# A change to a kernel

A Trainium2 kernel in raw Bass. Each change is traced through the code before it is run; then its result is given, and at the end why.

## The inputs

From the reference program:

~~~python
D_MODEL = 1024
BATCH = 1
SEQ = 256
DEPTH = 1
N_MIXERS = 4
EPS = 1e-6
CONV_WIDTH = 31
HGRN_EXPAND = 128
HGRN_HEADS = D_MODEL // HGRN_EXPAND
HGRN_CHUNK = 64
POOL_WINDOWS = (2, 4, 8, 16)
POOL_GROUPS = len(POOL_WINDOWS)
POOL_DIM = D_MODEL // POOL_GROUPS
SB_HEADS = 16
SB_HEAD_DIM = D_MODEL // SB_HEADS
SB_BLOCK = 128
MOE_GROUPS = 4
MOE_EXPERTS_PER_GROUP = 8
MOE_EXPERTS = MOE_GROUPS * MOE_EXPERTS_PER_GROUP
MOE_TOP_K = 2
MOE_HIDDEN = D_MODEL // 2
MOE_BLOCK = 128
DEPTH_2 = 2
N_A = DEPTH_2 // 2
N_B = DEPTH_2 - N_A
H_A = 16
NOPE_A = 64
ROPE_A = 32
V_A = 64
Q_LORA = 768
KV_LORA = 256
WIDTH_A = H_A * V_A
QBLOCK = 128
H_B = 16
HD_B = 64
WIDTH_B = H_B * HD_B
MOBA_BLOCK = 256
MOBA_TOPK = 3
QCHUNK = 8
THETA = 10000.0
LN_EPS = 1e-5
RMS_EPS = 1e-6
ALPHA = (2 * DEPTH_2) ** 0.25
BETA = (8 * DEPTH_2) ** (-0.25)
_drawn_inputs = setup_inputs
def setup_inputs(seed=0):
    out = dict(first_inputs(seed))
    for name, value in second_inputs(seed + 1).items():
        if name != "x":
            out[name + "_2"] = value
    return out
def setup_inputs(seed=0):
    import zlib
    import numpy as np
    out = dict(_drawn_inputs(seed))
    spreads = {}
    factors = {'ada_b': 3.007,
     'norm_mix_g': 5.403,
     'conv_b_in': 8.0,
     'conv_b_dw': 7.356,
     'conv_ln_g': 4.909,
     'conv_ln_b': 6.692,
     'moe_b_rg': 8.0,
     'moe_b_re': 8.0,
     'mla_q_norm_2': 8.0,
     'mla_kv_norm_2': 8.0}
    for name, (base, spread) in spreads.items():
        noise = np.random.default_rng([zlib.crc32(name.encode()), seed]).standard_normal(out[name].shape)
        drawn = base * np.exp(spread * noise) if base else spread * noise
        out[name] = __import__('jax').numpy.asarray(drawn.astype(out[name].dtype))
    for name, factor in factors.items():
        out[name] = (out[name] * factor).astype(out[name].dtype)
    return out
~~~

## The kernel

This version passes the check below. Parts that the changes do not touch are left out, as marked.

~~~python
from contextlib import ExitStack
import numpy as np
import concourse.bass as bass
from concourse import mybir
ALU = mybir.AluOpType
ACT = mybir.ActivationFunctionType
F32 = mybir.dt.float32
I32 = mybir.dt.int32
AX = mybir.AxisListType
P = 128
T = 256
NT = T // P
D = 1024
KD = D // P
TAPS = 31
EXPERTS = 32
GROUPS = 4
PER_GROUP = EXPERTS // GROUPS
CHOICES = GROUPS + EXPERTS
HIDDEN = 512
KF = HIDDEN // P
SLOTS_A = 2 * T
WIN = 64
# ... lines 24 to 29 left out
HEADS = 16
NOPE, ROPE = 64, 32
QK = NOPE + ROPE
HD = 64
KQ = 768 // P
KKV = 256 // P
SCALE_A = QK ** -0.5
# ... lines 37 to 42 left out
PEELED = EXPERTS - LOOPS * BODY
# ... lines 44 to 46 left out
SUMS = 3
LAST = KD - 1
PE_ORDER = (0, 1, 2, 3, 4, LAST, 5, 6)
DIAGS = 8
# ... lines 51 to 57 stand in the diff
R_STRICT, R_IOTA = 0, P
R_IOTA32 = R_IOTA
R_IOTA2 = P + SLOTS_A
R_COLS = 2 * P + SLOTS_A
A_MASK, A_COS, A_SIN = 0, T, 2 * T
A_COLS = 3 * T
# ... lines 64 to 73 left out
def two_blocks(nc, A, out):
    with ExitStack() as ctx:
        def sb(name, shape, dt=F32):
            return ctx.enter_context(nc.sbuf_tensor(name, shape, dt))
        sems = {}
        def sem(name):
            if name not in sems:
                sems[name] = ctx.enter_context(nc.semaphore(name))
            return sems[name]
        R0 = RING * SLOT
        R = R0 + KD * T
# ... lines 85 to 91 left out
        ps = [ctx.enter_context(nc.psum_tensor(f"bank{i}", [P, 512], F32)) for i in range(8)]
# ... lines 93 to 137 left out
        cq = area(R, KQ + KKV, T)
# ... lines 139 to 144 left out
        raw = area(R + 6144, 4, 2 * T)
        prob = area(R + 8192, 4, 3 * P)
        prob_t = area(R + 9728, 4, 3 * P)
        ac = arena[:, R + 11264:R + 11264 + A_COLS]
# ... lines 149 to 157 left out
        x_rows = area(R, NT, D)
        affine = area((RING_C + 1) * SLOT, 4, D)
        stats = area(R + 12312, NT, 20)
        def slot(s, k=KD, n=512):
            return arena[:, s * SLOT:s * SLOT + k * n].rearrange("p (k n) -> p k n", k=k)
        use, fills, reads = {}, [0] * 8, [0] * 8
        def plan(name, b, readers=1, counted=1):
            use[name] = (b, fills[b], reads[b], reads[b] + readers)
            fills[b] += counted
            reads[b] += readers
# ... lines 168 to 180 left out
        plan("mean1", 4, readers=0)
# ... lines 182 to 184 left out
        for g, banks in enumerate(((2, 3), (4, 7), (0, 0))):
            for t in range(NT):
                plan(("tok", t, g), banks[t], counted=int(t == 1 or g < 2), readers=0)
# ... lines 188 to 194 left out
        for j in range(KD):
            plan(("first", j), 1 + j % 7)
        for half in range(2):
# ... lines 198 to 200 left out
        for n in range(4):
            plan(("acc", n), 4 + n, readers=2, counted=0)
        plan("ms3", 5)
        for j in range(KQ + KKV):
            plan(("cq", j), j % 4)
# ... lines 206 to 208 left out
        for j in range(KD):
            plan(("gate", 0, j), j % 4)
        for t in range(NT):
# ... lines 212 to 220 stand in the diff
                    for j in range(KD):
                        plan(("raw", n, j), (j + 2) % 4, readers=2)
                    for w in range(KD if n else NT):
# ... lines 224 to 226 left out
            if layer == 0:
                for t in range(NT):
                    for half in range(2):
                        plan(("rows", t, half), 6 + half)
            for i in range(HEADS):
# ... lines 232 to 238 left out
            for t in range(NT):
                for half in range(2):
                    if layer == 0:
                        plan(("back", t, half), 4 + 2 * t + half, readers=4)
        def may_fill(pe, name):
            b, _, before, _ = use[name]
            if before:
                pe.wait_ge(sem(f"bank{b}_read"), before)
            return ps[b]
        def filled(eng, name):
            b, n, _, _ = use[name]
            eng.wait_ge(sem(f"bank{b}_full"), n + 1)
            return ps[b]
        def full(name):
            return sem(f"bank{use[name][0]}_full")
        def read(name):
            return sem(f"bank{use[name][0]}_read")
        def moved(eng, name):
            b, _, _, after = use[name]
            eng.wait_ge(sem(f"bank{b}_read"), after)
        def partly_moved(eng, name, n):
            b, _, before, _ = use[name]
# ... lines 261 to 271 left out
        def chunk(name, s, parts, last):
            chunks.append((name, s, parts, last))
        order = [("ada", i) for i in range(4)] + [("glu", i) for i in range(4)] \
            + [("ada", i) for i in range(4, 10)] + [("proj1", 0), ("proj1", 1), ("ada", 10), ("ada", 11)]
        for i, (kind, n) in enumerate(order):
# ... lines 277 to 279 left out
            elif kind == "glu":
# ... lines 281 to 301 left out
        for kind, w in (("kv", A["w_kv"]), ("in", A["w_in_b"])):
            for n in range(4):
                s = next_c()
                if n < 2:
                    last = ("raw", int(kind == "in"), 4 * n + 3)
                else:
                    last = ("v2", 1, n - 2) if kind == "kv" else ("gate", 1, 4 * n - 5)
# ... lines 309 to 321 left out
        def arrived(eng, name):
            eng.wait_ge(sem(f"slot{place[name]}"), landed[name])
            return place[name]
# ... lines 325 to 338 left out
        def _(sp):
            def load(i):
                _, s, parts, _ = chunks[i]
                for dst, src in parts:
                    sp.dma_start(dst, src).then_inc(sem(f"slot{s}"), 16)
# ... lines 344 to 346 left out
            for i in range(CHUNKS_A):
                if i >= RING:
                    filled(sp, chunks[i - RING][3])
                if chunks[i][0] in (("ada", 3), ("glu", 0)):
# ... lines 351 to 355 left out
                    sp.dma_start(arena[:, s * SLOT + half:(s + 1) * SLOT], src[:, half:SLOT]) \
                        .then_inc(sem(f"slot{s}"), 16)
                else:
                    load(i)
            def load_matrix(e, b, m):
                s = 3 * b + m
                src = expert_w[m][bass.ds(e, 1)].rearrange("e p n -> p (e n)")
                sp.dma_start(whole(s), src).then_inc(sem(f"slot{s}"), 16)
# ... lines 364 to 382 left out
            last, b = EXPERTS - 1, PEELED - 1
            sp.wait_ge(gu_full, last - BODY + 1)
            half = SLOT // 2
            for lo in (0, half):
                for m in range(2):
                    s = 3 * b + m
                    src = expert_w[m][last:last + 1].rearrange("e p n -> p (e n)")
                    sp.dma_start(arena[:, s * SLOT + lo:s * SLOT + lo + half], src[:, lo:lo + half]) \
                        .then_inc(sem(f"slot{s}" if lo else f"last_upper{m}"), 16)
            sp.wait_ge(y_full, last - BODY)
# ... lines 393 to 426 left out
        def _(pool):
# ... lines 428 to 468 left out
            def first_window(e):
# ... lines 470 to 472 left out
                for t in range(NT):
                    ins = pool.tensor_scalar(weighted[e][:, t, :], rc[:, R_IOTA2:R_IOTA2 + P], own[:, e, t:t + 1],
                                             own[:, e, NT + t:NT + t + 1], ALU.is_equal, ALU.mult)
                ins.then_inc(win_ready, 1)
# ... lines 477 to 498 left out
            def add_squares(ready, base, first, n):
                for k in range(1, n):
# ... lines 501 to 503 left out
                    pool.tensor_tensor(sq2[:, first, :], sq2[:, first, :], sq2[:, first + k, :], ALU.add) \
# ... lines 505 to 507 left out
            add_squares("squared5", 0, 0, KQ)
            add_squares("squared5", KQ, KQ, KKV)
            pool.wait_ge(sem("krope_ready"), 1)
# ... lines 511 to 520 stand in the diff
                pool.tensor_scalar(prob[:, b, 0:P], prob[:, b, 0:P], srec[:, b, 0:1], 0.0, ALU.mult, ALU.add)
# ... lines 522 to 527 stand in the diff
                    partly_moved(pool, ("raw", n, j), 1)
                    if n == j == 0:
                        pool.wait_ge(sem("moba_in"), 16)
                    pool.tensor_tensor(raw_b[:, j, :], raw_b[:, j, :], ac[:, A_COS:A_COS + T], ALU.mult) \
# ... lines 532 to 536 left out
            for i in range(2):
                for t in range(NT):
                    if i:
                        pool.wait_ge(sem("rows_scaled"), t + 1)
                    pool.tensor_tensor(x_rows[:, t, :], x_rows[:, t, :], affine[:, i, :], ALU.add if i else ALU.mult) \
                        .then_inc(sem("rows_shifted" if i else "rows_scaled"), 1)
            for i in range(HEADS):
                scale_probs(HEADS + i)
            for t in range(NT):
                x = x_rows[:, t, SPLIT:D]
# ... lines 547 to 554 left out
        def _(act):
# ... lines 556 to 566 left out
            def ada_row(i, at, n):
                bank = filled(act, ("ada", i))
                act.activation(rows_of(i)[:, at * P:(at + n) * P], bank[:, 0:n * P], ACT.Copy) \
# ... lines 570 to 586 left out
            def convolved(j):
                act.wait_ge(sem("sums_used"), j + 1)
                bank = ps[use[("conv", j)][0]]
                act.activation(y[:, j, :], bank[:, 0:T], ACT.Copy).then_inc(read(("conv", j)), 1)
            made = [0]
            def products(j, first, last):
                moved(act, ("glu_a", j))
                for i in range(first, min(last, POOL_TAPS[j])):
# ... lines 595 to 616 left out
            act.activation(y[:, LAST, :], bank[:, 0:T], ACT.Copy).then_inc(read("late"), 1)
# ... lines 618 to 630 left out
            def tok_bank(eng, t, g):
                lo, hi = TOK_GROUPS[g]
# ... lines 633 to 643 left out
            for g in range(3):
                lo, hi = TOK_GROUPS[g]
# ... lines 646 to 654 left out
            for j in range(KD):
                name = ("first", j)
# ... lines 657 to 667 left out
            def move_turned(full_sem, n, b, done):
                act.wait_ge(full_sem, n)
                act.activation(turned_e[b], T_BANK[:, :], ACT.Copy).then_inc(done, 1)
# ... lines 671 to 695 left out
            for j in range(KD):
                partly_moved(act, ("acc", j // 2), j % 2 + 1)
                act.activation(x_raw[:, j, :], xT[:, j, :], ACT.Copy, scale=col("final_g", j)).then_inc(sem("x_raw"), 1)
            for j in range(KD):
                act.activation(sq2[:, j, :], xT[:, j, :], ACT.Square).then_inc(sem("squared3"), 1)
            act.dma_start(ac, A["k_mla"]).then_inc(sem("mla_in"), 16)
            act.dma_start(arena[:, R + 12352:R + 12352 + KD * ROPE], A["w_rope"][0]).then_inc(sem("wrope_in"), 16)
            norm_std("ms3", D, eps6)
            for j in range(KQ + KKV):
                moved(act, ("cq", j))
                act.activation(sq2[:, j, :], cq[:, j, :], ACT.Square).then_inc(sem("squared5"), 1)
            def latent_std(i, name):
                act.wait_ge(sem("latent_var"), i + 1)
                act.activation(std2, ps[use[name][0]][:, T:2 * T], ACT.Sqrt).then_inc(read(name), 1)
# ... lines 710 to 713 left out
            act.activation(raw[NOPE:QK, 3, 0:T], bank[NOPE:QK, 0:T], ACT.Copy).then_inc(read("krope"), 1)
# ... lines 715 to 718 left out
            for t in range(NT):
                name = ("v1", t, 0)
                bank = filled(act, name)
                act.activation(v[:, t, 0:512], bank[:, :], ACT.Copy).then_inc(read(name), 1)
            for g in range(HEADS // 4):
                name = ("kn", g)
# ... lines 725 to 742 stand in the diff
                            moved(act, ("s", layer, i))
                            act.activation(prob[:, b, 0:P], prob[:, b, 0:P], ACT.Exp, bias=smin[:, b, 0:1],
                                           scale=-1.0, accum_out=ssum[:, b, 0:1]).then_inc(sem("exp_done"), 1)
                            act.activation(prob[:, b, P:3 * P], prob[:, b, P:3 * P], ACT.Exp,
                                           bias=smin[:, b, 1:2], scale=-1.0, accum_out=ssum[:, b, 1:2]) \
                                .then_inc(sem("exp_done"), 1)
                    if n:
                        for i in (2 * n - 2, 2 * n - 1):
                            name = ("pt", layer, i)
                            bank = filled(act, name)
                            if i >= 4:
                                filled(act, ("o", layer, (i - 4) // 2))
                            act.activation(prob_t[:, i % 4, :], bank[:, 0:3 * P], ACT.Copy).then_inc(read(name), 1)
# ... lines 756 to 769 left out
            act.dma_start(ac[:, A_COS:A_COS + B_COLS], A["k_moba"]).then_inc(sem("moba_in"), 16)
            out_norm(0)
            for n in range(2):
                for j in range(KD):
                    name = ("raw", n, j)
# ... lines 775 to 777 left out
                    act.activation(raw_b[:, j, :], bank[:, 0:T], ACT.Copy).then_inc(read(name), 1)
                for w in range(KD if n else NT):
# ... lines 780 to 783 left out
                    else:
                        act.activation(v[:, w, 0:512], bank[:, :], ACT.Copy).then_inc(read(name), 1)
# ... lines 786 to 788 left out
        def _(pe):
            pe.sem_inc(t_full, C_T)
            pe.wait_ge(sem("consts_in"), 16)
            def total(name, src, tiles, ready):
                bank = may_fill(pe, name)
                for k in range(tiles):
                    ready(k)
                    mm = pe.matmul(bank[:, 0:T], ones, src[:, k, :], start=(k == 0), stop=(k == tiles - 1))
                mm.then_inc(full(name), 1)
            def project(name, w, lo, m, rhs, k0=0, n=T, at=0, part=0, tiles=KD, done=True, ready=None):
                bank = ps[use[name][0]]
                for k in range(tiles):
                    if ready:
                        ready(k)
                    mm = pe.matmul(bank[part:part + m, at:at + n], w[:, k, lo:lo + m], rhs[:, k0 + k, :],
                                   start=(k == 0), stop=(k == tiles - 1))
                if done:
                    mm.then_inc(full(name), 1)
            def ada(first, n):
                pe.wait_ge(sem("c_ready"), 1)
                bank = may_fill(pe, ("ada", first))
                if n == 2:
                    ws = [slot(arrived(pe, ("ada", first + i))) for i in range(n)]
# ... lines 812 to 816 left out
                    mm.then_inc(full(("ada", first)), 1)
# ... lines 818 to 831 left out
                mm.then_inc(full(("ada", first)), 1)
            def ada_columns(first, at, n, to):
# ... lines 834 to 838 left out
                mm.then_inc(full(("mod", first)), 1)
            for b in range(4, 8):
                pe.matmul(ps[b][:, 0:T], ones, consts[:, 0:T], start=True, stop=True).then_inc(sem("primed"), 1)
# ... lines 842 to 893 left out
            def add_to_mean(first, last):
# ... lines 895 to 899 left out
                if last == KD:
                    mm.then_inc(full("mean1"), 1)
# ... lines 902 to 919 left out
            def token_major(g):
                lo, hi = TOK_GROUPS[g]
                for t in range(NT):
# ... lines 923 to 928 left out
                    if g < 2 or t == 1:
                        mm.then_inc(full(("tok", t, g)), 1)
            def logits(first, last):
# ... lines 932 to 936 left out
                if last == KD:
                    mm.then_inc(full("logit_rows"), 1)
# ... lines 939 to 948 left out
            pe.matmul(bank[0:1, 0:CHOICES], ones[0:1, 0:1], brow[0:1, :], start=False, stop=True) \
                .then_inc(full("shift_row"), 1)
# ... lines 951 to 953 left out
            pe.matmul(bank[:, 0:CHOICES], ones[0:1, :], shift_row, start=True, stop=True).then_inc(full("shift_all"), 1)
# ... lines 955 to 965 left out
            mm.then_inc(full("logit"), 1)
# ... lines 967 to 977 left out
            pe.matmul(bank[:, 64:96], ones, picked[:, 1, :], start=False, stop=True).then_inc(full("rank"), 1)
            for j in range(KD):
# ... lines 980 to 987 left out
                mm.then_inc(full(name), 1)
            def gather(half):
                for j in range(KD):
# ... lines 991 to 996 left out
                    mm.then_inc(full(name), 1)
# ... lines 998 to 1006 left out
            def turn(b):
                for t in range(NT):
                    lo = KF * WIN + t * P
# ... lines 1010 to 1029 left out
            def begin(e, b, uses, first=False):
                if not first:
                    pe.wait_ge(win_ready, e + 1)
                def both():
                    pe.wait_ge(sem(f"slot{3 * b}"), uses(3 * b, 0))
                    pe.wait_ge(sem(f"slot{3 * b + 1}"), uses(3 * b + 1, 0))
# ... lines 1036 to 1047 left out
                gate_up(b, slot(3 * b + 1), slot(3 * b), ready).then_inc(gu_full, 1)
            def finish(e, b, uses, second=False, third=False):
                b1, b2 = (b - 1) % BODY, (b - 2) % BODY
                pe.wait_ge(hid_ready, e)
                turn(b1).then_inc(t_full, 1)
                if not second:
                    pe.wait_ge(y_moved, e - 1)
                    combine(b2, first=third)
                pe.wait_ge(sem(f"slot{3 * b1 + 2}"), uses(3 * b1 + 2, -1 if b == 0 else 0))
                pe.wait_ge(t_moved, e)
                down(b1, slot(3 * b1 + 2, KF, D)).then_inc(y_full, 1)
            def last_uses(s, back):
                return (LOOPS + 1 + back) * 16 + EXPERT_BASE[s]
            for e in range(BODY):
                begin(e, e, lambda s, back: EXPERT_BASE[s] + 16, first=e == 0)
# ... lines 1063 to 1079 left out
            with pe.If(more):
                with pe.Fori(0, 3 * EXPERTS) as n:
                    pe.wait_ge(sem("over_window"), n + 1)
                    gate_up(0, slot(1), slot(0)).then_inc(sem("over_gate_up"), 1)
                    pe.wait_ge(sem("over_hidden"), n + 1)
                    turn(0).then_inc(sem("over_turned"), 1)
                    pe.wait_ge(sem("over_turned_moved"), n + 1)
                    down(0, slot(2, KF, D)).then_inc(sem("over_down"), 1)
                    pe.wait_ge(sem("over_down_moved"), n + 1)
                    combine(0).then_inc(sem("over_done"), 1)
            def sum_of(name, at, added):
                bank = may_fill(pe, name)
                pe.wait_ge(sem("squares_added"), added)
                pe.matmul(bank[:, 0:T], ones, sq2[:, at, :], start=True, stop=True).then_inc(full(name), 1)
            for n in range(2):
                w = slot(arrived(pe, ("cq", n)))
                for j in range(4 * n, 4 * n + 4):
                    may_fill(pe, ("cq", j))
                    project(("cq", j), w, (j % 4) * P, P, x_raw,
# ... lines 1099 to 1101 left out
            sum_of("msq", 0, KD - 1 + KQ - 1)
            pe.wait_ge(sem("wrope_in"), 16)
            may_fill(pe, "krope")
            pe.wait_ge(sem("x_normed"), KD)
            project("krope", wrope, 0, ROPE, xT, part=NOPE)
            sum_of("mskv", KQ, KD - 1 + KQ - 1 + KKV - 1)
            for j in range(KD):
                if j % 4 == 0:
                    w = slot(arrived(pe, ("gate", 0, j // 4)))
                may_fill(pe, ("gate", 0, j))
                project(("gate", 0, j), w, (j % 4) * P, P, xT)
            w = slot(arrived(pe, "ukv"), KKV, 2048)
            wv = w.rearrange("p k (h c) -> p k h c", c=P)
            def values_a(t, n):
                name = ("v1", t, n)
                bank = may_fill(pe, name)
                for k in range(KKV):
                    pe.wait_ge(sem("latent_ready"), KQ + k + 1)
                    mm = pe.matmul(bank[:, :].rearrange("p (h c) -> p h c", c=HD), cq[:, KQ + k, t * P:(t + 1) * P],
                                   wv[:, k, 8 * n:8 * n + 8, NOPE:P], start=(k == 0), stop=(k == KKV - 1))
# ... lines 1122 to 1141 stand in the diff
                    for c in range(4):
# ... lines 1143 to 1148 stand in the diff
                    name = ("v2", t, 1)
                    bank = may_fill(pe, name) if k == 0 else ps[use[name][0]]
                    mm = pe.matmul(bank[:, :], xT[:, k, t * P:(t + 1) * P], w[:, k, :],
                                   start=(k == 0), stop=(k == KD - 1), skip_group_check=True)
                    if k == KD - 1:
                        mm.then_inc(full(name), 1)
            def to_rows(t, half):
                name = ("rows", t, half)
                bank = may_fill(pe, name)
                for j in range(4):
                    mm = pe.transpose(bank[:, j * P:(j + 1) * P], xT[:, 4 * half + j, t * P:(t + 1) * P], ident)
                mm.then_inc(full(name), 1)
            def out_part(layer, t, halves, ws, first, last):
                for half in halves:
                    name = ("out", layer, t, half)
                    bank = may_fill(pe, name) if first == 0 else ps[use[name][0]]
                    for k in range(first, last):
# ... lines 1166 to 1169 left out
                    if last == KD:
                        mm.then_inc(full(name), 1)
            def attention(layer, q_of, k_of, ready, fill):
                ws = [slot(place["wo", layer, half]) for half in range(2)]
                for n in range(PAIRS + 2):
                    if n < PAIRS:
                        ready(n)
                        names = [("s", layer, 2 * n + c) for c in range(2)]
                        banks = [may_fill(pe, name) for name in names]
                        for c in range(2):
                            pe.matmul(banks[c][:, 0:P], q_of(2 * n + c)[:, 0:P], k_of(2 * n + c)[:, 0:P],
                                      start=True, stop=True)
# ... lines 1182 to 1188 stand in the diff
                            for half in range(2):
                                arrived(pe, ("wo", layer, half))
                        out_part(layer, 0, range(2), ws, *OUT_PARTS[n])
                    if 1 <= n <= PAIRS:
                        for i in (2 * n - 2, 2 * n - 1):
                            name = ("pt", layer, i)
                            bank = may_fill(pe, name)
                            pe.wait_ge(sem("probs_ready"), HEADS * layer + i + 1)
# ... lines 1197 to 1199 left out
                            mm.then_inc(full(name), 1)
                    if n >= 2:
                        name = ("o", layer, n - 2)
                        bank = may_fill(pe, name)
# ... lines 1204 to 1215 left out
                        mm.then_inc(full(name), 1)
            def out_layer(layer):
                ws = [slot(place["wo", layer, half]) for half in range(2)]
                out_part(layer, 0, range(2), ws, OUT_PARTS[max(OUT_PARTS)][1], KD)
                for half in range(2):
                    out_part(layer, 1, (half,), ws, 0, KD)
                    if layer == 0:
                        if half:
                            w = slot(arrived(pe, ("kv", 0)))
                            for j in range(EARLY):
                                may_fill(pe, ("raw", 0, j))
                                project(("raw", 0, j), w, j * P, P, xT[:, :, 0:P], n=P, done=False,
                                        ready=(lambda k: partly_moved(pe, ("back", 0, k // 4), k % 4 + 1)) if j == 0 else None)
                        turn_back(half)
            def turn_back(t):
                pe.wait_ge(sem("row_normed"), t + 1)
                for half in range(2):
                    name = ("back", t, half)
                    bank = may_fill(pe, name)
                    for j in range(4):
                        mm = pe.transpose(bank[:, j * P:(j + 1) * P],
                                          x_rows[:, t, (4 * half + j) * P:(4 * half + j + 1) * P], ident)
                    mm.then_inc(full(name), 1)
            def ready_a(n):
                if n == 0:
                    pe.wait_ge(sem("krope_spread"), 1)
                    for g in range(HEADS // 4):
                        moved(pe, ("kn", g))
                    pe.wait_ge(sem("mla_in"), 16)
                    for t in range(NT):
                        moved(pe, ("v1", t, 0))
# ... lines 1247 to 1256 stand in the diff
                for t in range(NT):
                    partly_moved(pe, ("back", t, k // 4), k % 4 + 1)
            for n, kind in enumerate(("kv", "in")):
                for j in range(KD):
                    if j % 4 == 0:
                        w = slot(arrived(pe, (kind, j // 4)))
                    early = n == 0 and j < EARLY
                    if not early:
                        may_fill(pe, ("raw", n, j))
                    project(("raw", n, j), w, (j % 4) * P, P, xT[:, :, P:T] if early else xT,
                            n=P if early else T, at=P if early else 0, ready=layer_ready if n == j == 0 else None)
                if n == 0:
                    w = slot(arrived(pe, (kind, 2)))
                    for t in range(NT):
                        name = ("v2", t, 0)
                        bank = may_fill(pe, name)
# ... lines 1273 to 1275 left out
                        mm.then_inc(full(name), 1)
                    arrived(pe, (kind, 3))
                else:
                    for j in range(KD):
                        if j % 4 == 0:
                            w = slot(arrived(pe, (kind, 2 + j // 4)))
                        may_fill(pe, ("gate", 1, j))
# ... lines 1283 to 1288 left out
            attention(1, lambda i: qb[HD * (i % 2):HD * (i % 2) + HD, i // 2, :],
                      lambda i: kb[HD * (i % 2):HD * (i % 2) + HD, i // 2, :], ready_b,
                      lambda n: values_b(slot(place["kv", 3]), sum(VALUE_PARTS[:n]), VALUE_PARTS[n]))
            out_layer(1)
        @block.vector
        def _(dve):
            steps = [0]
            def then(ins):
                steps[0] += 1
                ins.then_inc(sem("vector_step"), 1)
# ... lines 1299 to 1307 left out
            def rstd_of(name):
                return inverse(name, ps[use[name][0]][:, T:2 * T])
# ... lines 1310 to 1349 left out
            def tap(j, i):
                to, w, side = ps[use[("conv", j)][0]][:, 0:T], PE_TAPS[j] + POOL_TAPS[j] + i, j % 2
                done = sem("tap_odd" if side else "tap_even")
                if i == 0:
# ... lines 1354 to 1357 left out
                    ins = dve.tensor_scalar(to, u[:, j, w:w + T], col("conv_w_dw", w * KD + j), col("conv_b_dw", j),
                                            ALU.mult, ALU.add)
                else:
                    dve.wait_ge(done, taps_done[side])
                    ins = dve.scalar_tensor_tensor(out=to, in0=u[:, j, w:w + T], scalar=col("conv_w_dw", w * KD + j),
                                                   in1=to, op0=ALU.mult, op1=ALU.add)
                if w == TAPS - 1:
                    ins.then_inc(sem("chain_odd" if side else "chain_even"), 1)
                else:
                    ins.then_inc(done, 1)
# ... lines 1368 to 1430 left out
            for t in range(NT):
                ins = dve.scalar_tensor_tensor(out=logit[:, t, :], in0=bank[:, t * 64:t * 64 + CHOICES],
                                               scalar=rstd_tok[:, t:t + 1], in1=shift_all, op0=ALU.mult, op1=ALU.add)
                if t == 0:
                    ins.then_inc(sem("first_logit"), 1)
            ins.then_inc(read("logit"), 1)
# ... lines 1437 to 1439 left out
            def first_max(values, n, most, flags, cand, picked):
                then(dve.tensor_reduce(most, values, AX.X, ALU.max))
                then(dve.tensor_tensor(flags, values, wide(most, n), ALU.is_equal))
                for t in range(NT):
                    ins = dve.scalar_tensor_tensor(out=cand[:, t, :], in0=flags[:, t, :], scalar=-64.0,
                                                   in1=iota32[:, 0:n], op0=ALU.mult, op1=ALU.add)
                    if t < NT - 1:
                        ins.then_inc(sem("first_half"), 1)
                        first[0] += 1
                then(ins)
                dve.wait_ge(sem("first_half"), first[0])
                then(dve.tensor_reduce(mn, cand, AX.X, ALU.min))
                then(dve.tensor_tensor(picked, cand, wide(mn, n), ALU.is_equal))
            first = [0]
# ... lines 1454 to 1529 left out
            for r in range(1, 4):
                lo = EXPERTS + 4 + EXPERTS * (r - 1)
# ... lines 1532 to 1570 left out
            def latent(j):
                bank = filled(dve, ("cq", j))
                dve.tensor_copy(cq[:, j, :], bank[:, 0:T]).then_inc(read(("cq", j)), 1)
# ... lines 1574 to 1578 left out
            dve.tensor_scalar(eps_var, ps[use["ms3"][0]][:, 0:T], EPS / D, EPS * EPS, ALU.mult, ALU.add) \
# ... lines 1580 to 1582 left out
            for j in range(2, KQ + KKV):
# ... lines 1584 to 1591 left out
            latent_var("msq", KQ * P)
            latent_var("mskv", KKV * P)
            rq = rstd_of("msq")
            for j in range(KQ):
                moved(dve, ("cq", j))
                dve.scalar_tensor_tensor(out=cq[:, j, :], in0=cq[:, j, :], scalar=col("mla_q_norm_2", j), in1=rq,
                                         op0=ALU.mult, op1=ALU.mult).then_inc(sem("latent_ready"), 1)
            rkv = rstd_of("mskv")
            for j in range(KKV):
                moved(dve, ("cq", KQ + j))
                dve.scalar_tensor_tensor(out=cq[:, KQ + j, :], in0=cq[:, KQ + j, :],
# ... lines 1603 to 1605 left out
            cosA = ac[NOPE:QK, A_COS:A_COS + T]
            sinA = ac[NOPE:QK, A_SIN:A_SIN + T]
            dve.wait_ge(sem("mla_in"), 16)
            moved(dve, "krope")
            k_raw, k_turn = raw[NOPE:QK, 3, 0:T], raw[NOPE:QK, 3, T:2 * T]
            then(dve.stream_shuffle(k_turn, k_raw, swap))
            then(dve.tensor_tensor(k_turn, k_turn, sinA, ALU.mult))
            then(dve.tensor_tensor(k_raw, k_raw, cosA, ALU.mult))
            dve.tensor_tensor(k_raw, k_raw, k_turn, ALU.add).then_inc(sem("krope_ready"), 1)
            for g in range(HEADS // 4):
                name = ("kn", g)
# ... lines 1617 to 1637 stand in the diff
                name = ("s", layer, i)
                bank = filled(dve, name)
                if i >= 4:
                    filled(dve, ("pt", layer, i - 4))
# ... lines 1642 to 1644 left out
                dve.wait_ge(sem("scores_part"), HEADS * layer + i + 1)
# ... lines 1646 to 1648 left out
            def attention(layer, scale):
                for n in range(PAIRS + 3):
                    if n < PAIRS:
                        lowest(layer, 2 * n, scale)
                    if 1 <= n <= PAIRS:
                        b = (2 * n - 2) % 4
                        dve.wait_ge(sem("exp_done"), 2 * (HEADS * layer + 2 * n))
                        dve.reciprocal(srec[:, b:b + 2, :].rearrange("p b t -> p (b t)"),
                                       ssum[:, b:b + 2, :].rearrange("p b t -> p (b t)")) \
                            .then_inc(sem("sum_inverse"), 1)
                    if n < PAIRS:
# ... lines 1660 to 1673 stand in the diff
                name = ("v2" if layer else "v1", t, 1)
                bank = filled(dve, name)
                dve.tensor_copy(v[:, t, 512:D], bank[:, :]).then_inc(read(name), 1)
# ... lines 1677 to 1681 left out
            def out_norm(layer):
                for t in range(NT):
                    for half in range(2):
                        name = ("out", layer, t, half)
                        if layer == 0:
                            moved(dve, ("rows", t, half))
                        elif half == 0:
# ... lines 1689 to 1692 left out
                        x = x_rows[:, t, half * 512:(half + 1) * 512]
# ... lines 1694 to 1700 left out
                    if layer == 0:
                        dve.wait_ge(sem("row_inverse"), t + 1)
                        dve.tensor_scalar(x_rows[:, t, :], x_rows[:, t, :], stats[:, t, 12:13],
                                          stats[:, t, 15:16], ALU.subtract, ALU.mult).then_inc(sem("row_normed"), 1)
                    else:
                        x = x_rows[:, t, 0:SPLIT]
# ... lines 1707 to 1723 left out
            for n in range(2):
                for j in range(KD):
                    name = ("raw", n, j)
                    bank = filled(dve, name)
                    partly_moved(dve, name, 1)
                    for lo in range(0, P, half_hd):
                        to = lo + half_hd if lo % HD == 0 else lo - half_hd
                        ins = dve.tensor_tensor(turned[to:to + half_hd, j, :], bank[lo:lo + half_hd, 0:T],
                                                ac[lo:lo + half_hd, A_SIN:A_SIN + T], ALU.mult)
                        if lo < P - half_hd:
                            steps[0] += 1
                            ins.then_inc(sem("vector_step"), 1)
                    ins.then_inc(read(name), 1)
# ... lines 1737 to 1744 left out
def tiles(w, n):
# ... lines 1746 to 1779 left out
def shape_constants():
# ... lines 1781 to 1795 left out
    mla[:, A_COS:A_COS + T] = np.tile(cos, (P // ROPE, 1))
# ... lines 1797 to 1816 left out
~~~

## The check

Each version is built for the chip and then run in the instruction-level simulator with its race detector on. The run must end, and the outputs must be finite and agree with the reference within bounds. A version can fail by a data race, a semaphore race, a deadlock, NaN or inf, wrong values, a read of memory that it has not written, or a refusal by the build. The simulator fills memory that was never written with NaN and refuses most reads of bytes that still belong to an earlier tile.

## Change 1, to the kernel above

~~~diff
--- before.py
+++ after.py
@@ -51,7 +51,8 @@
 SPLIT = 640
 PAIRS = HEADS // 2
 EARLY = 2
-VALUE_PARTS = (3, 3, 3, 3, 2, 2)
+VALUE_PARTS = (3, 3, 3, 3, 2, 2, 0)
+FILLED = 7
 OUT_PARTS = {6: (0, 1), 7: (1, 2), 8: (2, 4), 9: (4, 6)}
 C_IDENT, C_ONES = 0, P
 TOK_GROUPS = ((0, 4), (4, 7), (7, 8))
@@ -212,9 +213,11 @@
             plan(("v1", t, 0), t)
         for g in range(HEADS // 4):
             plan(("kn", g), g % 4, readers=2)
-        for g in range(HEADS // 4):
+        for g in range(HEADS // 4 - 1):
             plan(("qn", g), g % 2, readers=2)
             plan(("qr", g), 2 + g % 2)
+        plan(("qn", 3), 6, readers=2)
+        plan(("qr", 3), 7)
         for layer in (0, 1):
             if layer:
                 for n in range(2):
@@ -511,10 +514,12 @@
             src = raw[NOPE:QK, 3, 0:T].unsqueeze(1).broadcast_to((ROPE, HEADS, T))
             pool.tensor_copy(kh[NOPE:QK, :, :], src).then_inc(sem("krope_spread"), 1)
             pool.wait_ge(sem("krope_spread"), 1)
-            for g in range(HEADS // 4):
+            def query_cos(g, b):
                 pool.wait_ge(sem("q_shuffled"), g + 1)
-                pool.tensor_tensor(raw[:, g % 2, 0:T], raw[:, g % 2, 0:T], ac[:, A_COS:A_COS + T],
+                pool.tensor_tensor(raw[:, b, 0:T], raw[:, b, 0:T], ac[:, A_COS:A_COS + T],
                                    ALU.mult).then_inc(sem("q_cos"), 1)
+            for g in range(HEADS // 4 - 1):
+                query_cos(g, g % 2)
             def scale_probs(n):
                 pool.wait_ge(sem("sum_inverse"), n // 2 + 1)
                 b = n % 4
@@ -522,6 +527,8 @@
                 pool.tensor_scalar(prob[:, b, P:3 * P], prob[:, b, P:3 * P], srec[:, b, 1:2], 0.0,
                                    ALU.mult, ALU.add).then_inc(sem("probs_ready"), 1)
             for i in range(HEADS):
+                if i == 6:
+                    query_cos(3, 3)
                 scale_probs(i)
             for n in range(2):
                 for j in range(KD):
@@ -725,18 +732,39 @@
                 bank = filled(act, name)
                 act.activation(kh[0:NOPE, 4 * g:4 * g + 4:2, :], bank[0:NOPE, :].rearrange("p (h n) -> p h n", h=2),
                                ACT.Copy).then_inc(read(name), 1)
-            for g in range(HEADS // 4):
+            def query_nope(g):
                 name = ("qn", g)
                 bank = filled(act, name)
                 act.activation(qh[0:NOPE, 4 * g:4 * g + 4:2, :], bank[0:NOPE, :].rearrange("p (h n) -> p h n", h=2),
                                ACT.Copy).then_inc(read(name), 1)
+            def query_rope(g, b):
                 name = ("qr", g)
                 bank = filled(act, name)
-                if g >= 2:
-                    act.wait_ge(sem("q_ready"), g - 1)
-                act.activation(raw[:, g % 2, 0:T], bank[:, 0:T], ACT.Copy).then_inc(read(name), 1)
+                act.activation(raw[:, b, 0:T], bank[:, 0:T], ACT.Copy).then_inc(read(name), 1)
+            for g in range(HEADS // 4 - 1):
+                query_nope(g)
+                if g == 2:
+                    act.wait_ge(sem("q_ready"), 1)
+                query_rope(g, g % 2)
+            def rows_moved(t, half):
+                name = ("rows", t, half)
+                bank = filled(act, name)
+                act.activation(x_rows[:, t, half * 512:(half + 1) * 512], bank[:, :], ACT.Copy).then_inc(read(name), 1)
             def attention(layer):
                 for n in range(PAIRS + 1):
+                    if layer == 0:
+                        if n == 2:
+                            query_nope(3)
+                        if n == 3:
+                            act.wait_ge(sem("krope_spread"), 1)
+                            query_rope(3, 3)
+                        if n == 5:
+                            rows_moved(0, 0)
+                        if n == 6:
+                            rows_moved(0, 1)
+                            rows_moved(1, 0)
+                        if n == 7:
+                            rows_moved(1, 1)
                     if n < PAIRS:
                         for i in (2 * n, 2 * n + 1):
                             b = i % 4
@@ -1122,20 +1150,21 @@
                 mm.then_inc(full(name), 1)
             for t in range(NT):
                 values_a(t, 0)
-            def pairs(name, w, heads, lo, rhs, k0, tiles):
-                bank = may_fill(pe, name)
-                for c in range(2):
+            def pairs(name, w, heads, lo, rhs, k0, tiles, columns=(0, 1)):
+                bank = may_fill(pe, name) if columns[0] == 0 else ps[use[name][0]]
+                for c in columns:
                     for k in range(tiles):
                         for half in range(2):
                             mm = pe.matmul(bank[half * NOPE:(half + 1) * NOPE, c * T:(c + 1) * T],
                                            w[:, k, heads + 2 * c + half, lo:lo + NOPE], rhs[:, k0 + k, :],
                                            start=(k == 0), stop=(k == tiles - 1), skip_group_check=True)
-                mm.then_inc(full(name), 1)
+                if columns[-1] == 1:
+                    mm.then_inc(full(name), 1)
             for g in range(HEADS // 4):
                 pairs(("kn", g), wv, 4 * g, 0, cq, KQ, KKV)
-            for g in range(HEADS // 4):
-                w = slot(arrived(pe, ("uq", g)), KQ, 384).rearrange("p k (h c) -> p k h c", c=QK)
-                pairs(("qn", g), w, 0, 0, cq, 0, KQ)
+            def query_slot(g):
+                return slot(arrived(pe, ("uq", g)), KQ, 384).rearrange("p k (h c) -> p k h c", c=QK)
+            def query_rope(g, w):
                 name = ("qr", g)
                 bank = may_fill(pe, name)
                 for k in range(KQ):
@@ -1143,6 +1172,10 @@
                         mm = pe.matmul(bank[ROPE * c:ROPE * (c + 1), 0:T], w[:, k, c, NOPE:QK], cq[:, k, :],
                                        start=(k == 0), stop=(k == KQ - 1), skip_group_check=True)
                 mm.then_inc(full(name), 1)
+            for g in range(HEADS // 4 - 1):
+                w = query_slot(g)
+                pairs(("qn", g), w, 0, 0, cq, 0, KQ)
+                query_rope(g, w)
             def values_b(w, lo, n):
                 for i in range(lo, lo + n):
                     t, k = divmod(i, KD)
@@ -1182,7 +1215,7 @@
                         for c in range(2):
                             pe.matmul(banks[c][:, P:3 * P], q_of(2 * n + c)[:, P:T], k_of(2 * n + c)[:, 0:T],
                                       start=True, stop=True).then_inc(full(names[c]), 1)
-                    if n < 6:
+                    if n < FILLED:
                         fill(n)
                     if n in OUT_PARTS:
                         if n == min(OUT_PARTS):
@@ -1247,10 +1280,19 @@
                 moved(pe, ("qn", n // 2))
                 pe.wait_ge(sem("q_ready"), n // 2 + 1)
             def fill_a(n):
-                if n < NT:
-                    values_a(n, 1)
-                else:
-                    to_rows(*divmod(n - NT, 2))
+                if n < 2:
+                    pairs(("qn", 3), query_slot(3), 0, 0, cq, 0, KQ, (n,))
+                elif n == 2:
+                    query_rope(3, query_slot(3))
+                elif n < 5:
+                    values_a(n - 3, 1)
+                if n == 4:
+                    to_rows(0, 0)
+                elif n == 5:
+                    to_rows(0, 1)
+                    to_rows(1, 0)
+                elif n == 6:
+                    to_rows(1, 1)
             attention(0, lambda i: qh[0:QK, i, :], lambda i: kh[0:QK, i, :], ready_a, fill_a)
             out_layer(0)
             def layer_ready(k):
@@ -1617,21 +1659,29 @@
                 bank = filled(dve, name)
                 dve.tensor_copy(kh[0:NOPE, 4 * g + 1:4 * g + 4:2, :],
                                 bank[NOPE:2 * NOPE, :].rearrange("p (h n) -> p h n", h=2)).then_inc(read(name), 1)
-            for g in range(HEADS // 4):
+            def query_nope(g):
                 name = ("qn", g)
                 bank = filled(dve, name)
                 dve.tensor_copy(qh[0:NOPE, 4 * g + 1:4 * g + 4:2, :],
                                 bank[NOPE:2 * NOPE, :].rearrange("p (h n) -> p h n", h=2)).then_inc(read(name), 1)
+            def query_turn(g, b):
                 moved(dve, ("qr", g))
-                q, turn = raw[:, g % 2, 0:T], raw[:, g % 2, T:2 * T]
+                q, turn = raw[:, b, 0:T], raw[:, b, T:2 * T]
                 dve.stream_shuffle(turn, q, swap).then_inc(sem("q_shuffled"), 1)
                 dve.wait_ge(sem("q_shuffled"), g + 1)
                 then(dve.tensor_tensor(turn, turn, ac[:, A_SIN:A_SIN + T], ALU.mult))
+            def query_add(g, b, first, last):
+                q, turn = raw[:, b, 0:T], raw[:, b, T:2 * T]
                 dve.wait_ge(sem("q_cos"), g + 1)
-                for c in range(4):
+                for c in range(first, last):
                     part = slice(ROPE * c, ROPE * (c + 1))
                     ins = dve.tensor_tensor(qh[NOPE:QK, 4 * g + c, :], q[part], turn[part], ALU.add)
-                ins.then_inc(sem("q_ready"), 1)
+                if last == 4:
+                    ins.then_inc(sem("q_ready"), 1)
+            for g in range(HEADS // 4 - 1):
+                query_nope(g)
+                query_turn(g, g % 2)
+                query_add(g, g % 2, 0, 4)
             mask = ac[:, A_MASK:A_MASK + T]
             def lowest(layer, i, scale):
                 b = i % 4
@@ -1660,14 +1710,15 @@
                         lowest(layer, 2 * n + 1, scale)
                     if n >= 3:
                         merge(layer, n - 3)
-                    if layer == 0 and n < NT:
-                        values(layer, n)
-                    elif layer == 0 and n < 6:
-                        t, half = divmod(n - NT, 2)
-                        name = ("rows", t, half)
-                        bank = filled(dve, name)
-                        dve.tensor_copy(x_rows[:, t, half * 512:(half + 1) * 512], bank[:, :]) \
-                            .then_inc(read(name), 1)
+                    if layer == 0:
+                        if n == 2:
+                            query_nope(3)
+                        elif n == 3:
+                            query_turn(3, 3)
+                        if n in (3, 4):
+                            values(layer, n - 3)
+                        if n in (4, 5):
+                            query_add(3, 3, 2 * (n - 4), 2 * (n - 4) + 2)
                     elif layer and n in (2, 5):
                         values(layer, n // 3)
             def values(layer, t):
~~~

### Trace

1. Hunks in order.
 - `VALUE_PARTS` gains a seventh entry 0; new `FILLED = 7`.
 - Plan: `("qn", 3)` goes to bank 6 and `("qr", 3)` to bank 7.
 - Pool: `query_cos(g, b)`, with group 3 in raw slot 3 before `scale_probs(6)`.
 - ACT: group 3 queries move to n=2 and n=3. New `rows_moved` copies at n=5 (0,0), n=6 (0,1) and (1,0), n=7 (1,1).
 - PE: `pairs` gains `columns`; `query_slot` and `query_rope` are split out; group 3 leaves the prologue.
 - PE attention: `if n < FILLED`.
 - `fill_a`: qn3 at n=0,1; qr3 at 2; v1 at 3,4; rows at 4,5,6.
 - DVE: query work is split into functions; group 3 runs at n=2 to 5; v1 reads at n=3,4; row copies are removed.

2. Seven parts and layer 1. For n=6 the call is `values_b(..., 16, 0)`, whose `range(16, 16)` is empty. The first six parts are still 3+3+3+3+2+2 = 16. DVE reads v2 at n=2 and 5, and part sums 6 (n=0,1) and 16 (n=0..5) give t=1 complete in PE trip 5. Layer 1 is unchanged.

3. Does `columns` lose a wait or an increment on bank 6? At n=0 `columns[0] == 0` takes `may_fill`; `columns[-1] == 1` is false, so nothing is incremented. At n=1 the same bank is taken without a wait and `mm.then_inc(full(name), 1)` fires once, as planned. The trips write columns 0:256 and 256:512. Each starts its own groups with k=0. A later `start` clears bits of the whole bank in its quadrants (the Trainium skill's PSUM page), but column 0's group has already finished, and data is not cleared. No loss.

4. Raw slot 3. K rope lies in `raw[NOPE:QK, 3, :]`. Could ACT's copy at n=3 overwrite it before Pool spreads it? `act.wait_ge(sem("krope_spread"), 1)` follows Pool's `tensor_copy` reading it, and that copy itself followed `krope_ready`, after DVE's last use of both halves. `raw` ends at R+6144+2048 = R+8192, where `prob` starts. Closed by that wait.

5. Query 3 chain. PE fills qr3 in trip 2; ACT copies at n=3; DVE shuffles at n=3, giving `q_shuffled` 4; Pool takes `query_cos(3, 3)` after `scale_probs(5)`. That needs `sum_inverse` 3, incremented by DVE n=3 before `query_turn`. `q_cos` 4 is then available to DVE n=4. DVE adds c=0,1 at n=4 and c=2,3 at n=5, then increments `q_ready` to 4. PE asks for 4 in `ready_a(6)`. DVE reaches n=5 only on scores of trip 5. Its `lowest` call for i=10 asks for pt(6), made in PE trip 4 after Pool's probability 6. No cycle here.

6. qn3 readers: `readers=2`, ACT at n=2 and DVE at n=2, each incrementing bank 6's read. Their destinations are qh heads 12, 14 and 13, 15. `moved(pe, ("qn", n // 2))` with n=6 covers both. Full counts and readers agree.

7. `x_rows` and `cq` both start at R: 2×1024 and 8×256 are both 2048 columns. May `rows_moved(0, 0)` overwrite latents still being read? PE's last `cq` reads are `values_a(1, 1)` in trip 4, issued before `to_rows(0, 0)` in that trip. ACT waits for that transpose's full increment. The TensorE page says MATMULs start and complete in program order, so those reads precede the copy. The new ACT writer is also seen by DVE through `moved(dve, ("rows", t, half))` in `out_norm`.

8. Fill banks through trip 5. Rows are printed on `6 + half`. The v1(t,1) plan lines are left out; they must be compatible with fill order. Rows(0,1) is made in trip 5, and rows(1,0) in the same trip waits for bank 6's rows(0,0), read by ACT at the top of n=5. ACT gets there after pt(6), pt(7), which PE made at the end of trip 4. Progress continues.

9. PE trip 6: scores 12, 13; then `fill(6)` = `to_rows(1, 1)` on bank 7. Its `may_fill` needs rows(0,1) read, done by ACT at the top of n=6. ACT gets there after pt(8), pt(9) from PE trip 5. The transpose goes out.

10. Still trip 6, `n in OUT_PARTS` is true: `out_part(layer, 0, range(2), ws, 0, 1)`. With `first == 0` both halves run `may_fill` for `("out", 0, 0, half)`. Does one of these need rows(1,1) read? The plan of `out` is in left-out lines 232 to 238. Printed facts limit it: rows occupy 6 and 7, and before the change trip 5 ended the fills and trip 6 began output. Output stays live from trip 6 to 9, while score, pt and o banks are still cycling; bank pair 6/7 is precisely what fills vacate. Raw early parts use banks 2 and 3, and the first back pair uses 4 and 5, which also fits. So out(0,0,1) on bank 7 is a strong inference, not a printed line.

11. If so, its wait is for bank 7's count including rows(1,1). Who increments it? ACT's `rows_moved(1, 1)` under `if n == 7`. Before this ACT must finish n=6, whose end is `for i in (2 * n - 2, 2 * n - 1)`: `filled(act, ("pt", 0, 10))` and 11. PE makes pt(10), pt(11) in `if 1 <= n <= PAIRS` of trip 6, which stands after `out_part` in the same trip.

12. The cycle: PE in `may_fill(out half 1)` waits for ACT's read of rows(1,1); ACT waits for pt(10), behind PE's wait. PE's sequencer executes its stream in order, so pt(10) cannot be issued ahead. Before the change DVE moved rows(1,1) at its n=5, with no dependence on PE's trip 6 pt, so the wait was harmless. Half 0 on bank 6 is not affected: rows(1,0) is read at the top of ACT n=6.

13. Could DVE or Pool release it? Neither increments bank 7 for rows any more; DVE's old copy was removed. If `out` has other banks, no cycle is visible.

14. Remaining places. Raw slot 0 reuse by group 2 keeps `q_ready` ≥ 1. Slot release for `("uq", 3)` rests on left-out chunk lines. ACT reading PSUM and writing fp32 SBUF is legal.

15. Ranking: the trip 6 cycle of steps 9 to 12 would be certain on every schedule, given output on banks 6 and 7. Its one unseen premise is that assignment. No data race or unwritten read was found beside it. The forecast is that the kernel stops in layer 0's attention, PE waiting on `bank7_read` and ACT on pt(10).

Verdict before the run: it deadlocks (chance of passing: 27 in 100).

### Result

The version deadlocked.

~~~text
DeadlockException: Deadlock detected!
simulate(): machine quiescent with 17 timeline(s) still parked — deadlock:
  Core 0: PE waits for ACT, ACT waits for PE.
  The program has branches, so an instruction said to be still to come may never run.
  Core 0: PE is stuck at I-4855 (Matmult, kernel.py:1201): bank7_read (Sem147) is 13 and must be >= 14. ACT I-1593 (Activation, kernel.py:752) would add 1, but comes 4 ins
~~~

## Trying a fix

Steps 10 to 12 found this fault: PE's stuck Matmult at line 1201 lies in `out_part`, and `bank7_read` at 13 lacks the increment of `rows_moved(1, 1)`, line 752 on ACT. The message is cut after "4 ins". That copy must precede pt(10), at n == 6.

~~~diff
--- before.py
+++ after.py
@@ -764,5 +764,4 @@
                             rows_moved(0, 1)
                             rows_moved(1, 0)
-                        if n == 7:
                             rows_moved(1, 1)
                     if n < PAIRS:
~~~

At n == 6 ACT now waits for the transpose of PE trip 6, which stands before `out_part` and needs only the read of rows(0,1), made just before on ACT. Scores 12 and 13 need no later ACT work of n=6, so the 14th read arrives. Counts and areas stay the same. The remaining risk is a fault later in the kernel that the deadlock hid, likely small, since the printed orders of raw slot 3 and `x_rows` hold. Chance of passing: 86 in 100.

The patched version passed the check.

The run confirms that the patched version passes in the simulator (not run on a chip). The patch cures the cycle and keeps the row copy on ACT. Exponentials 12 and 13 now follow the trip 6 transpose. Issuing the `pt` block before `out_part` is another place, untested. "needs only the read of rows(0,1)" holds for bank 7; PE also passes `ready_a(6)` and scores 12 and 13 first.

## Why change 1 failed

The deciding rule comes from the code: each engine's stream holds its wait ahead of the instruction the other engine waits for. Before the change DVE copied rows (1,1) in its own trip 5, needing no `pt` of trip 6. The Trainium skill's debugging page names unsatisfiable semaphore waits as a hang, so a chip would hang too (not run).

The trace in hindsight. The forecast was right: steps 9 to 12 decided it and hold. Step 10 rested on left-out plan lines and called bank 7 for output half 1 "a strong inference"; the message settles it, and with it the doubt kept open in step 13. Step 8 left the v1 bank plan open and step 14 the slot release of `("uq", 3)`. Both also stand in the patched version, which ran to the end in the simulator.

To carry over. When PSUM evacuation moves to another engine or a later trip, find the next fill of that bank on the PE and check that the new copy does not sit behind a wait for something the PE issues after that fill.
